# A change to a kernel

A Trainium2 kernel in raw Bass. Each change is traced through the code before it is run; then its result is given, and at the end why.

## The inputs

From the reference program:

~~~python
D_MODEL = 1024
BATCH = 1
SEQ = 1024
DEPTH = 1
DEC_BATCH = 8
DEC_SEQ = 4
PAST_LEN = 512
PAGE_SIZE = 128
N_META = 16
MIX_WIDTH = D_MODEL
POOL_WIDTH = MIX_WIDTH // 2
POOL_WINDOWS = (2, 4, 8, 16)
POOL_GROUP = POOL_WIDTH // len(POOL_WINDOWS)
POOL_HIST = max(POOL_WINDOWS) - 1
ATTN_WIDTH = MIX_WIDTH - POOL_WIDTH
HEAD_DIM = 64
N_HEADS = ATTN_WIDTH // HEAD_DIM
SB_BLOCK = 128
SB_BIAS_HI = -2.0
SB_BIAS_LO = -9.0
N_GROUPS = 4
EXPERTS_PER_GROUP = 8
N_EXPERTS = N_GROUPS * EXPERTS_PER_GROUP
TOP_K = 2
D_EXPERT = D_MODEL // 2
MOE_BLOCK = 64
EPS = 1e-6
kernel_name = 'hymba_pool_stickbreak_hmoe_step'
_drawn_inputs = setup_inputs
def setup_inputs(seed: int = 0) -> dict:
    key = jax.random.key(seed)
    ks = jax.random.split(key, 24)
    f32 = jnp.float32
    n_pages = PAST_LEN // PAGE_SIZE
    n_used = DEC_BATCH * n_pages
    n_phys = n_used + n_used // 4
    nrm = lambda k, shape, s: jax.random.normal(k, shape, f32) * s
    page_table = jax.random.permutation(ks[5], n_phys)[:n_used].reshape(DEC_BATCH, n_pages).astype(jnp.int32)
    sb_bias = jnp.broadcast_to(jnp.linspace(SB_BIAS_HI, SB_BIAS_LO, N_HEADS, dtype=f32), (DEPTH, N_HEADS)) + nrm(ks[20], (DEPTH, N_HEADS), 0.05)
    return {
        'x_prompt': nrm(ks[0], (BATCH, SEQ, D_MODEL), 1.0),
        'x_sample': nrm(ks[1], (DEC_BATCH, DEC_SEQ, D_MODEL), 1.0),
        'cache_k': nrm(ks[2], (DEPTH, n_phys, PAGE_SIZE, N_HEADS, HEAD_DIM), 1.0),
        'cache_v': nrm(ks[3], (DEPTH, n_phys, PAGE_SIZE, N_HEADS, HEAD_DIM), 1.0),
        'state_pool': nrm(ks[4], (DEPTH, DEC_BATCH, POOL_HIST, POOL_WIDTH), 1.0),
        'page_table': page_table,
        'meta_tokens': nrm(ks[6], (N_META, D_MODEL), 1.0),
        'norm_mix': 1.0 + nrm(ks[7], (DEPTH, D_MODEL), 0.02),
        'w_in': nrm(ks[8], (DEPTH, D_MODEL, POOL_WIDTH + 3 * ATTN_WIDTH), D_MODEL ** -0.5),
        'g_q': 1.0 + nrm(ks[9], (DEPTH, HEAD_DIM), 0.02),
        'g_k': 1.0 + nrm(ks[10], (DEPTH, HEAD_DIM), 0.02),
        'sb_bias': sb_bias,
        'w_pool': nrm(ks[11], (DEPTH, len(POOL_WINDOWS), POOL_GROUP, POOL_GROUP), POOL_GROUP ** -0.5),
        'pool_scale': 1.0 + nrm(ks[12], (DEPTH, POOL_WIDTH), 0.02),
        'w_out': nrm(ks[13], (DEPTH, MIX_WIDTH, D_MODEL), MIX_WIDTH ** -0.5),
        'norm_ffn': 1.0 + nrm(ks[14], (DEPTH, D_MODEL), 0.02),
        'w_group': nrm(ks[15], (DEPTH, D_MODEL, N_GROUPS), D_MODEL ** -0.5),
        'w_expert': nrm(ks[16], (DEPTH, D_MODEL, N_EXPERTS), D_MODEL ** -0.5),
        'w_gate': nrm(ks[17], (DEPTH, N_EXPERTS, D_MODEL, D_EXPERT), D_MODEL ** -0.5),
        'w_up': nrm(ks[18], (DEPTH, N_EXPERTS, D_MODEL, D_EXPERT), D_MODEL ** -0.5),
        'w_down': nrm(ks[19], (DEPTH, N_EXPERTS, D_EXPERT, D_MODEL), D_EXPERT ** -0.5),
    }
def setup_inputs(seed=0):
    import zlib
    import numpy as np
    out = dict(_drawn_inputs(seed))
    spreads = {}
    factors = {'g_q': 23.775, 'pool_scale': 2.938, 'norm_ffn': 3.341}
    for name, (base, spread) in spreads.items():
        noise = np.random.default_rng([zlib.crc32(name.encode()), seed]).standard_normal(out[name].shape)
        drawn = base * np.exp(spread * noise) if base else spread * noise
        out[name] = __import__('jax').numpy.asarray(drawn.astype(out[name].dtype))
    for name, factor in factors.items():
        out[name] = (out[name] * factor).astype(out[name].dtype)
    return out
~~~

## The kernel

This version passes the check below. Parts that the changes do not touch are left out, as marked.

~~~python
import math
import concourse.bass as bass
from concourse import mybir
F32 = mybir.dt.float32
F32R = mybir.dt.float32r
I32 = mybir.dt.int32
U32 = mybir.dt.uint32
ACT = mybir.ActivationFunctionType
ALU = mybir.AluOpType
AXX = mybir.AxisListType.X
P = 128
D = 1024
KT = D // P
SEQ, META = 1024, 16
TP = SEQ + META
DB, DS = 8, 4
# ... lines 17 to 20 left out
LAST = NT - 1
TAILP = TP - P * LAST
H, HD = 8, 64
HP = H // 2
PW = 512
AW = H * HD
# ... lines 27 to 29 left out
PAST, PAGE = 512, 128
NPG = PAST // PAGE
EPS = 1e-6
CG = 256
NK = TP
SQ = 4
# ... lines 36 to 68 left out
def hybrid_step(nc, x_prompt, x_sample, cache_k, cache_v, state_pool, page_table, meta_tokens,
# ... lines 70 to 74 left out
    def place(name, shape, dtype, at):
        size = 4
        for n in shape[1:]:
            size *= n
        size = -(-size // 32) * 32
        assert base <= at and at + size <= end, (name, at, size, end)
        return nc.alloc_sbuf_tensor_at(name, shape, dtype, offset=at), at + size
    at_x = base
    xh, at = place("xh", [P, KT, T], F32R, at_x)
    xl, at_w = place("xl", [P, KT, T], F32R, at)
    w_raw, w_hi, w_lo = [], [], []
    at = at_w
    for i in range(2):
        for lst, nm, dt in ((w_raw, "w_raw", F32), (w_hi, "w_hi", F32R), (w_lo, "w_lo", F32R)):
            tns, at = place(f"{nm}{i}", [P, KT, CG], dt, at)
            lst.append(tns)
    at_q = at
    cat, at = place("cat", [P, LAST, 2, KT, P], F32R, at_x)
    cat_tail, at = place("cat_tail", [P, 2, KT, ROWS[-1]], F32R, at)
# ... lines 94 to 100 left out
    vv, at_m = place("vv", [P, NT, AW], F32, at)
    xt = []
    at = at_m
# ... lines 104 to 109 left out
    for i in range(2):
        tns, at = place(f"sq{i}", [P, CG], F32, at)
        sq.append(tns)
    for i in range(NKN):
        tns, at = place(f"kn{i}", [P, CG], F32, at)
# ... lines 115 to 133 left out
    smp_mask, at = place("smp_mask", [P, DB // SQ, ROWS[-1]], F32, at)
# ... lines 135 to 140 left out
    pt_sb, at = place("pt_sb", [1, DB * NPG], I32, at)
    at_u = at
    u_ext, at = place("u_ext", [P, NG, 16 + TP], F32, at_m)
    es, at = place("es", [P, NG, DB, 20], F32, at)
    d_tail, at = place("d_tail", [P, NG, ROWS[-1]], F32, at)
    wsmall = []
    for i in range(2):
        tns, at = place(f"wsmall{i}", [P, DB, 20], F32, at)
        wsmall.append(tns)
    assert at <= at_c
    wsum, at = [], at_u
    for i in range(2):
        tns, at = place(f"wsum{i}", [P, 16 + TP], F32, at)
        wsum.append(tns)
    NVS = 4
    v_up = [place(f"v_up{i}", [P, AW], F32, at_u + 4 * AW * i)[0] for i in range(NVS)]
    unseen, at = place("unseen", [P, NK], F32, at_w)
    qz, at = place("qz", [P, HP, DB, 32], F32, at)
    dv_tail, at = place("dv_tail", [TAILP, AW], F32, at)
    o_sb, at = place("o_sb", [P, AW], F32, at)
    NARROW = 4 * P
    keep, qT_sum, at_keep, at_sum = [], [], [], []
    for i in range(2):
        at_keep.append(at)
        tns, at = place(f"keep{i}", [P, 2 * NK], F32, at)
        keep.append(tns)
    for i in range(2):
        at_sum.append(at)
        tns, at = place(f"qsum{i}", [P, 2, NT, P], F32, at)
        qT_sum.append(tns)
    assert at <= at_q, (at, at_q)
    smp_keep, at = place("smp_keep", [P, NKS + 1], F32, at_keep[0] + 8 * NARROW)
    assert at <= at_keep[1]
    smp_w, at = place("smp_w", [P, NKS], F32, at_keep[1] + 8 * NARROW)
    assert at <= at_sum[0]
    smp_wT, at = place("smp_wT", [P, NPG + 1, P], F32, at_sum[0] + 4 * NARROW)
    assert at <= at_sum[1]
    slot = 4 * PAGE * SQ * NPG
    at_k = [at_u, at_m + 512]
    pgk = [place(f"pgk{i}", [PAGE, SQ, NPG, P], F32, at_k[i])[0] for i in range(2)]
    pgv = [place("pgv0", [PAGE, SQ, AW], F32, at_m + 512 + slot)[0], vv[:, NPG:NPG + SQ, :]]
    assert at_m + 512 + 2 * slot <= at_m + 4 * NG * (16 + TP) and NARROW == P * NPG
    kTs = [x[:, :, NARROW:NARROW + PAST] for x in (qT, kT)]
    w_r, at = place("w_r", [P, KT, NGRP + NE], F32, at_u + 4 * D)
    lg, at_b = place("lg", [P, NT, NGRP + NE], F32, at)
    xmid, at_e = place("xmid", [P, NT, D], F32, at_q)
# ... lines 187 to 196 stand in the diff
            tns, at = place(f"{nm}{n}", [P, KT, OCOLS[n][1]], F32R, at)
            lst.append(tns)
    assert at <= at_q
    assert at_m + 512 + 2 * w_part <= at_c and at_e + 2 * w_part <= at_m + 512
    size = 4 * KT * F
    at_cat, at_wo, at_xm = [[at + size * j for j in range(n)] for at, n in ((at_x, 4), (at_w, 3), (at_q, 3))]
    at_ring = [at_cat[0], at_cat[1], at_xm[0], at_cat[2], at_xm[1]] + at_wo + [at_cat[3], at_xm[2]]
    NWS = len(at_ring)
    w_ring = [place(f"w_ring{n}", [P, KT, F], F32, at)[0] for n, at in enumerate(at_ring)]
    assert 3 * size == 6 * 8 * KT * P
    assert at_w + 3 * size <= at_q and at_q + 3 * size <= at_e + size
    xg, xeT, yo = [], [], []
    at = at_e + size
    for i in range(2):
        tns, at = place(f"xg{i}", [P, D], F32, at)
        xg.append(tns)
    at_x2 = at
    for i in range(2):
        tns, at = place(f"xeT{i}", [P, KT, CAP], F32, at)
        xeT.append(tns)
    at_a = at
    assert at_a + 6400 <= at_ss
    at = at_c
    for i in range(2):
        tns, at = place(f"yo{i}", [CAP, D], F32, at)
        yo.append(tns)
    zrow, _ = place("zrow", [CAP, D], F32, at_c)
    hT, at = place("hT", [P, FT, CAP], F32, at_u)
    sgl, at = place("sgl", [CAP, F], F32, at)
    hid, at = place("hid", [CAP, F], F32, at)
    gffn, at = place("gffn", [P, D], F32, at_u)
    nT = [place(f"nT{i}", [P, KT, P], F32, at_e + 4 * D * i)[0] for i in range(2)]
    junk2, at = place("junk2", [P, D], F32, at_e + 8 * D)
    assert at <= at_e + size
    def table(at, limit, shapes):
        found = []
        for nm, shape, dt in shapes:
            tns, at = place(nm, shape, dt, at)
            found.append(tns)
        assert at <= limit, (at, limit)
        return found
# ... lines 238 to 240 left out
    (before, ones, io_row, io4, io8, jt, tok, prow, gmx, goh, gex, gw, oh, mx, gt, rk, tr, rsum, eb, bsum) = table(at_a, at_ss, (
        ("before", [P, P], F32), ("ones", [P, P], F32), ("io_row", [P, P], F32), ("io4", [P, NGRP], F32),
        ("io8", [P, EPG], F32), ("jt", [P, OVMAX], F32), ("tok", [P, NT], F32), ("prow", [P, 1], F32), ("gmx", [P, NT], F32),
        ("goh", [P, NT, NGRP], F32), ("gex", [P, NT, NGRP], F32), ("gw", [P, NT], F32), ("oh", [P, 2, NT, EPG], F32),
        ("mx", [P, 2, NT], F32), ("gt", [P, 2, NT], F32), ("rk", [P, 2, NT], F32), ("tr", [P, 2, NT], F32),
        ("rsum", [P, NT], F32), ("eb", [P, NT, NE], F32), ("bsum", [P, NT, NE], F32)))
# ... lines 247 to 259 left out
    def proj_ps(s):
        return bank[:, 2 + s % 4, 0:CG]
# ... lines 262 to 301 left out
    NSG = DB // SQ
    NKEY = NSG * HP
# ... lines 304 to 306 left out
    def smp_turn(g):
        return key_turn(HP * g + HP - 1) + 2
    TURNED, SUMMED, SUMMED_2, O_TURNED = 2, 3, 5, 6
# ... lines 310 to 318 left out
    for i in range(NU + 2):
        for k in range(NKEY):
            if i == key_turn(k):
                ring += [(("keys", k, j), "act" if j % 2 == 0 else "dve") for j in range(SQ)]
        for g in range(NSG):
            if i == smp_turn(g) + TURNED:
                ring += [(("weights", g, j), "act") for j in range(2)]
            if i == smp_turn(g) + O_TURNED:
# ... lines 327 to 333 left out
    def turned(*what):
        return ring_at[what] + 1
    def copied(*what):
        return freed_by(ring_at[what])[1]
    def smp_out(part, g, rows):
        lo = TAILP + SQ * DS * g
        return cat_tail[rows, part, HP:KT, lo:lo + SQ * DS].rearrange("p c (b j) -> p b c j", j=DS)
    SMP_STEP = P - 2 * DS
    def smp_in(n, half, rows):
        v = bank[rows, 4 + n % 2, 0:HP * SMP_STEP].rearrange("p (c n) -> p c n", n=SMP_STEP)
        wide = bank[rows, 4 + n % 2, :].rearrange("p (c b e) -> p b c e", c=HP, e=32)
        return wide[:, 0:SQ, :, DS * half:DS * half + DS]
# ... lines 346 to 399 left out
    s_t = sem("banks_transposed")
# ... lines 401 to 404 left out
    s_avs = sem("sample_values_summed")
# ... lines 406 to 412 left out
    s_wold = [sem(f"w_out_loaded{n}") for n in range(NO)]
    s_woh = sem("w_out_hi_ready")
    s_wol = sem("w_out_lo_ready")
# ... lines 416 to 420 left out
    s_zr = sem("zero_rows_ready")
# ... lines 422 to 459 left out
    s_pool = sem("pool_chain")
# ... lines 461 to 482 left out
    def tile_done(t):
        return wsteps.index((NO - 1, t)) + 1
# ... lines 485 to 501 left out
    k_scr = nc.dram_tensor("k_scr", [DB, NPG, PAGE, AW], F32).ap()
    v_scr = nc.dram_tensor("v_scr", [DB, NPG, PAGE, AW], F32).ap()
# ... lines 504 to 538 left out
    def weights_of(b, i, j):
        w = w_ring[slot_of(b, i, j)][:, :, :]
        return w if j < 2 else w.rearrange("p (f a) n -> p f (a n)", a=KT // FT)
# ... lines 542 to 565 left out
    with nc.allow_non_contiguous_dma(reason="small vectors and broadcasts"), blk as block:
        @block.sync
        def _(sp):
# ... lines 569 to 581 left out
            def load_w(n):
                kind, half = order[n]
                c = first_col[kind] + half * CG
# ... lines 585 to 587 left out
                sp.dma_start(w_raw[n % 2][:, :, :], w_in_v[:, :, c:c + CG]).then_inc(s_wld[n % 2], 16)
            def copy_page(n):
                src, dst = ((cache_k, k_scr), (cache_v, v_scr))[n // (DB * NPG)]
                b, j = n // NPG % DB, n % NPG
                page = sp.value_load(pt_sb[0:1, b * NPG + j:b * NPG + j + 1], min_val=0, max_val=cache_k.shape[0] - 1)
# ... lines 593 to 615 left out
            for s in range(NS):
# ... lines 617 to 626 left out
                if kind == "v":
                    sp.wait_ge(s_v, s + 1)
                    sp.dma_start(v_all[row0(t):row0(t) + r, half * CG:half * CG + CG],
                                 vv[0:r, t, half * CG:half * CG + CG]).then_inc(s_vst, 16)
                elif kind == "k":
                    m = s - NV
                    sp.wait_ge(s_kn, m + 1)
                    sp.dma_start(k_all[row0(t):row0(t) + r, half * CG:half * CG + CG],
# ... lines 635 to 648 left out
                if s >= NV:
                    while pages < min(2 * DB * NPG, 2 * (s - NV + 1)):
# ... lines 651 to 656 left out
            sp.wait_ge(s_cp, 16 * 2 * DB * NPG)
            def load_keys(k):
                g, hp = k // HP, k % HP
                if k >= 2:
                    sp.wait_ge(s_t, turned("keys", k - 2, SQ - 1))
                for b in range(SQ):
                    src = k_scr[SQ * g + b].rearrange("j p f -> p j f")[:, :, P * hp:P * hp + P]
                    sp.dma_start(pgk[k % 2][:, b, :, :], src).then_inc(s_kld[k % 2], 16)
            def load_values(n):
                g, c = n // NPG, n % NPG
                if n >= 2:
                    sp.wait_ge(s_avs, SQ * (n - 1))
                src = v_scr[SQ * g:SQ * g + SQ, c].rearrange("b p f -> p b f")
                sp.dma_start(pgv[n % 2][:, :, :], src).then_inc(s_vld[n % 2], 16)
            sp.wait_ge(s_uscr, 16)
            sp.dma_start(pool_s[:, HIST - DS:HIST, :],
                         u_scr.rearrange("(b s) w -> b s w", s=DS)).then_inc(s_ust, 16)
            sp.wait_ge(s_d, NG)
            load_keys(0)
            sp.wait_ge(s_pm, NUS)
            load_keys(1)
            load_values(0)
            for k in range(2, 4):
                load_keys(k)
            sp.wait_ge(s_ava, NARROW_FROM)
            sp.wait_ge(s_avb, NARROW_FROM)
            load_values(1)
            for k in range(4, NKEY):
                load_keys(k)
            sp.wait_ge(s_t, turned("keys", NKEY - 1, SQ - 1))
            for n in range(2, NPG):
                load_values(n)
            def load_w_out(n):
                lo, cols = OCOLS[n]
                sp.dma_start(wo_raw[n][:, :, :], w_out_v[:, :, lo:lo + cols]).then_inc(s_wold[n], 16)
            sp.wait_ge(s_cst2, 16 * NCONST)
            sp.wait_ge(s_ust, 48)
            load_w_out(0)
            for n in range(NPG, NSG * NPG):
                load_values(n)
            sp.wait_ge(s_ava, NU)
            sp.wait_ge(s_avb, NU)
            load_w_out(1)
            for t in tiles:
                lo = P * t - META
                if t == 0:
                    sp.dma_start(xmid[0:META, 0, :], meta_tokens).then_inc(s_xr[t], 16)
                    sp.dma_start(xmid[META:P, 0, :], x_prompt[0, 0:P - META, :]).then_inc(s_xr[t], 16)
                elif t < LAST:
                    sp.dma_start(xmid[:, t, :], x_prompt[0, lo:lo + P, :]).then_inc(s_xr[t], 32)
                else:
                    sp.dma_start(xmid[0:TAILP, t, :], x_prompt[0, lo:SEQ, :]).then_inc(s_xr[t], 16)
# ... lines 709 to 715 stand in the diff
            sp.dma_start(w_r[:, :, 0:NGRP], w_group.rearrange("(p kt) e -> p kt e", p=P)).then_inc(s_wr, 16)
            sp.dma_start(w_r[:, :, NGRP:NGRP + NE], w_expert.rearrange("(p kt) e -> p kt e", p=P)).then_inc(s_wr, 16)
            def load_half(j, e, b, i, half):
                part = (gate_v, up_v, down_v)[j][slice(e, e + 1) if type(e) is int else bass.ds(e, 1)].rearrange("a p k f -> (a p) k f")
                dst = weights_of(b, i, j)
                h = dst.shape[1] // 2
                k = slice(h * half, h * half + h)
                sp.dma_start(dst[:, k, :], part[:, k, :]).then_inc(s_wl[slot_of(b, i, j)][half], 16)
            def load_part(q):
                b, j = parts[q]
                for half in range(2):
                    free_part(q, half)
                    load_half(j, b, b, b % 2, half)
            def free_part(q, half):
                if q >= NWS:
                    b, j = parts[q - NWS]
                    sp.wait_ge(s_dp if j == 2 else s_gp, used(b, half))
            def load_pair(q):
                for half in range(2):
                    for p in (q, q + 1):
                        b, j = parts[p]
                        free_part(p, half)
                        load_half(j, b, b, b % 2, half)
            def load_further(e, b, i):
                sp.wait_ge(s_gp, 8 * b - 8)
                for half in range(2):
                    for j in range(2):
                        load_half(j, e, b, i, half)
                sp.wait_ge(s_dp, 8 * b - 8)
                for half in range(2):
                    load_half(2, e, b, i, half)
            sp.wait_ge(s_zr, 2)
            sp.dma_start(n_scr[T:NY, :], zrow[:, :]).then_inc(s_yst, 16)
            sp.dma_start(y_all[T:NY, :], zrow[:, :]).then_inc(s_yst, 16)
            for t in range(NT):
                r = ROWS[t]
                if t == LAST:
                    sp.wait_ge(s_wo, len(wsteps))
                    load_part(5)
                sp.wait_ge(s_n2, t + 1)
                sp.dma_start(n_scr[row0(t):row0(t) + r, :], xg[t % 2][0:r, :]).then_inc(s_nst[t % 2], 16)
# ... lines 757 to 792 left out
        def _(pool):
# ... lines 794 to 818 left out
            pool.wait_ge(s_xT, NT)
            for i in range(NKN):
                pool.wait_ge(s_kst[i], 16 * len([m for m in range(2 * NT) if m % NKN == i]))
            chain.link(pool.memset(u_ext[:, :, 0:16], 0.0))
            pool.memset(es[:, :, :, 0:1], 0.0).then_inc(s_pad, 1)
            pool.wait_ge(s_pr, ends[6])
            pool.wait_ge(s_wlo, 7)
            chain.link(pool.memset(unseen[:, :], 0.0))
            pool.affine_select(out=unseen[:, NK - P:NK], in_=unseen[:, NK - P:NK], compare_op=ALU.is_gt, fill=1.0,
                               base=0, pattern=[[-1, P]], channel_multiplier=1).then_inc(s_unseen, 1)
            pool.memset(qz[:, :, :, :], 0.0).then_inc(s_pad, 1)
            v_step(LAST)
            pool.wait_ge(s_dv, NT)
            pool.wait_ge(s_mask, 2)
            def diff(g):
                w = WINDOWS[g]
                pool.wait_ge(s_uc, u_copies(3 * g + 2))
                pool.wait_ge(s_ut, g + 1)
                src, n = u_ext[:, g, :], 1
                srcs = es[:, g, :, :]
                k = 0
                while n < w:
                    dst, dsts = wsum[k % 2], wsmall[k % 2]
                    chain.done(pool.tensor_tensor(dst[:, 2 * n - 1:16 + TP], src[:, 2 * n - 1:16 + TP],
                                                  src[:, n - 1:16 + TP - n], ALU.add))
                    chain.done(pool.tensor_tensor(dsts[:, :, 2 * n - 1 + 1:20], srcs[:, :, 2 * n - 1 + 1:20],
                                                  srcs[:, :, n:20 - n], ALU.add))
                    chain.settle()
                    src, srcs, n, k = dst, dsts, 2 * n, k + 1
                u, lo = u_ext[:, g, 16:16 + TP], PIECES[2][0]
                sums = src[:, 16:16 + TP]
                tail = d_tail[:, g, TAILP:TAILP + TS].rearrange("p (b j) -> p b j", j=DS)
                chain.done(pool.tensor_tensor(sums[:, 0:w - 1], sums[:, 0:w - 1], rcnt[:, 0:w - 1], ALU.mult))
                chain.done(pool.tensor_scalar(sums[:, w - 1:TP], sums[:, w - 1:TP], 1.0 / w, None, ALU.mult))
                chain.done(pool.tensor_scalar(tail, srcs[:, :, 16:20], 1.0 / w, None, ALU.mult))
                chain.settle()
                chain.done(pool.tensor_tensor(d_tail[:, g, 0:TAILP], sums[:, lo:TP], u[:, lo:TP], ALU.subtract))
                chain.done(pool.tensor_tensor(tail, tail, es[:, g, :, 16:20], ALU.subtract))
                chain.settle()
                pool.tensor_tensor(u[:, 0:lo], sums[:, 0:lo], u[:, 0:lo], ALU.subtract).then_inc(s_d, 1)
                pool.wait_ge(s_d, g + 1)
# ... lines 860 to 865 stand in the diff
            chain.link(pool.memset(ones[:, :], 1.0))
            chain.link(pool.memset(before[:, :], 1.0))
            chain.link(pool.affine_select(out=before[:, :], in_=before[:, :], compare_op=ALU.is_gt, fill=0.0,
                                          base=0, pattern=[[1, P]], channel_multiplier=-1))
            for out, pattern, first, mult in ((tok[:, :], [[P, NT]], -T, 1), (io4[:, :], [[1, NGRP]], -NGRP, 0),
                                              (io8[:, :], [[1, EPG]], -EPG, 0), (io_row[:, :], [[1, P]], 0, 0),
                                              (jt[:, :], [[CAP, OVMAX]], CAP, 0)):
                chain.link(pool.iota(out, pattern, base=first, channel_multiplier=mult,
                                     allow_small_or_imprecise_dtypes=True))
            pool.iota(prow[:, :], [[0, 1]], base=T, channel_multiplier=1,
                      allow_small_or_imprecise_dtypes=True).then_inc(s_tbl, 1)
            def rows_named(b, further):
                return (tab[:, b:b + 1] if b < NE else further[b % 2][:, 0:1]).bitcast(U32)
            def gather(b):
                i = b % 2
                pool.wait_ge(s_ix, 1 if b < NE else b - NE + 2)
                if b >= 2:
                    pool.wait_ge(s_xt, b - 1)
                pool.indirect_dma_start(out=xg[i][0:CAP, :], out_offset=None, in_=n_scr,
                                        in_offset=bass.IndirectOffsetOnAxis(ap=rows_named(b, gidx), axis=0),
                                        bounds_check=T - 1, oob_is_err=False).then_inc(s_gl[i], 16)
            def scatter(b):
                pool.wait_ge(s_ya, b + 1)
                pool.wait_ge(s_yd, b + 1)
                if b >= NE:
                    pool.wait_ge(s_sx2, b - NE + 1)
                pool.indirect_dma_start(out=y_all,
                                        out_offset=bass.IndirectOffsetOnAxis(ap=rows_named(b, sidx), axis=0),
                                        in_=yo[b % 2][:, :], in_offset=None, compute_op=ALU.add,
                                        bounds_check=NY - 1).then_inc(s_sc, 16)
            def moved(b):
                if b < NE - 3 or b >= NE:
                    pool.wait_ge(s_gl[(b + 3) % 2], 16 * ((b + 3) // 2 + 1))
                pool.wait_ge(s_sc, 16 * (b + 1))
            for i in range(2):
                pool.wait_ge(s_nst[i], 16 * len(range(i, NT, 2)))
            pool.wait_ge(s_yst, 16 * (NT + 2))
            for b in range(3):
                gather(b)
            for b in range(NE - 1):
                if b + 3 < NE:
# ... lines 907 to 924 left out
        def _(act):
# ... lines 926 to 957 left out
            for s in range(NS + 4):
# ... lines 959 to 963 left out
                if s < NV:
# ... lines 965 to 967 left out
                    act.activation(vv[0:r, t, half * CG:half * CG + CG], proj_ps(s)[0:r, :], ACT.Copy).then_inc(s_v, 1)
# ... lines 969 to 989 left out
            def keep_head(u, a):
# ... lines 991 to 996 left out
                if u >= 2:
                    act.wait_ge(s_t, turned("sum", u - 2, len(groups(u - 2)) - 1))
# ... lines 999 to 1038 left out
            def keep_past(g):
                act.wait_ge(s_zp, HP * SQ * (g + 1))
# ... lines 1041 to 1044 left out
            def copy_keys(k, j):
                n = ring_at["keys", k, j]
                act.wait_ge(s_t, turned("keys", k, j))
                if k >= 2:
                    act.wait_ge(s_zp, SQ * (k - 1))
                act.activation(kTs[k % 2][:, j, :], bank[:, 4 + n % 2, :], ACT.Copy).then_inc(s_te, 1)
            def copy_sample_weights(g):
                for j in range(2):
                    n = ring_at["weights", g, j]
                    act.wait_ge(s_t, turned("weights", g, j))
                    if g >= 1:
                        act.wait_ge(s_avs, SQ * NPG * g)
                    if j == 0:
                        act.activation(smp_wT[:, 0:NPG, :], t_ps(n), ACT.Copy).then_inc(s_te, 1)
                    else:
                        act.activation(smp_wT[0:ROWS[-1], NPG, :], t_ps(n)[0:ROWS[-1], 0, :], ACT.Copy).then_inc(s_te, 1)
            def copy_sample_o(g):
                act.wait_ge(s_avs, SQ * NPG * (g + 1))
                if g >= 1:
                    act.wait_ge(s_t, turned("smp", g - 1))
                act.activation(o_sb[:, :], o_smp_ps, ACT.Copy).then_inc(s_os, 1)
            def hi_sample(g):
                n = ring_at["smp", g]
                act.wait_ge(s_t, turned("smp", g))
                for half in range(2):
                    rows = slice(64 * half, 64 * half + 64)
                    last = act.activation(smp_out(HI, g, rows), smp_in(n, half, rows), ACT.Copy)
                last.then_inc(s_osh, 1)
            def pooling_hi(n):
                act.wait_ge(s_cst2, 16 * NCONST)
                act.wait_ge(s_pm, pool_count(n))
                for g, piece in pool_slots[n]:
                    src = pool_ps(g, piece)
                    if piece < 2:
                        last = act.activation(cat[:, 4 * piece:4 * piece + 4, HI, g, :], src.rearrange("p (t n) -> p t n", n=P),
                                              ACT.Copy, scale=pscale[:, g:g + 1])
                    else:
                        last = act.activation(cat_tail[:, HI, g, :], src[:, 0:ROWS[-1]], ACT.Copy, scale=pscale[:, g:g + 1])
                last.then_inc(s_ph, 1)
            def copy_sums(u):
                for j, group in enumerate(groups(u)):
                    n = ring_at["sum", u, j]
                    act.wait_ge(s_t, turned("sum", u, j))
                    if u == 0:
                        act.wait_ge(s_pr, NS + NUS)
                    if j == 0 and u >= 2:
                        act.wait_ge(s_ava, u - 1)
                        act.wait_ge(s_avb, u - 1)
                    a, c, many = group[0]
                    keys = P if c < LAST else TAILP
                    src = t_ps(n)[0:keys, 0:many * len(group), :]
                    dst = qT_sum[u % 2][0:keys, a, c:c + many, :]
                    if len(group) == 2:
                        src = src.rearrange("p (a c) n -> p a c n", a=2)
                        dst = qT_sum[u % 2][0:keys, :, c:c + many, :]
                    act.activation(dst, src, ACT.Identity, bias=one_col[0:keys, 0:1], scale=-1.0).then_inc(s_te, 1)
            def hi_o(t):
                act.wait_ge(s_ava, last_unit(t) + 1)
                act.wait_ge(s_avb, last_unit(t) + 1)
                r = P if t < LAST else TAILP
                act.activation(cat_tile(HI, t)[:, HP:KT, 0:r], o_ps(t)[:, :, 0:r], ACT.Copy).then_inc(s_oh, 1)
# ... lines 1106 to 1112 stand in the diff
                act.activation(wo_hi[n][:, :, :], wo_raw[n][:, :, :], ACT.Copy).then_inc(s_woh, 1)
            for i in range(NU + 3):
                for g in range(NSG):
                    if i == key_turn(HP * g) + 2:
                        keep_new(g)
                    if i == smp_turn(g):
                        keep_past(g)
                if 0 < i < NU:
                    keep_head(i, 0)
                for k in range(NKEY):
                    if i == key_turn(k):
                        copy_keys(k, 0)
                if 0 < i < NU:
                    keep_head(i, 1)
                for k in range(NKEY):
                    if i == key_turn(k):
                        copy_keys(k, 2)
                for g in range(NSG):
                    if i == smp_turn(g) + TURNED:
                        copy_sample_weights(g)
                    if i == smp_turn(g) + O_TURNED:
                        hi_sample(g)
                if 1 <= i <= NU:
                    copy_sums(i - 1)
                if 2 <= i < NU + 2 and i - 2 == last_unit(units[i - 2][0]):
                    hi_o(units[i - 2][0])
                if pool_slot(i) is not None:
                    pooling_hi(pool_slot(i))
# ... lines 1141 to 1147 stand in the diff
            def exps(q):
                lo, hi = BATCHES[q]
                act.wait_ge(s_gx, 2 * q + 1)
                act.activation(gex[:, lo:hi, :], gex[:, lo:hi, :], ACT.Exp).then_inc(s_ge, 1)
                act.wait_ge(s_gx, 2 * q + 2)
                act.activation(gt[:, 1, lo:hi], gt[:, 1, lo:hi], ACT.Exp).then_inc(s_ge, 1)
            for t in range(NT + 1):
                if t >= 1:
                    i, r = t - 1, ROWS[t - 1]
                    act.wait_ge(s_n2T, i + 1)
                    if i >= 2:
                        act.wait_ge(s_lgp, i - 1)
                    act.activation(nT[i % 2][:, :, 0:r], norm_ps(i)[:, :, 0:r], ACT.Copy).then_inc(s_n2c, 1)
                if t < NT:
                    r, c = ROWS[t], slice(t % 2, t % 2 + 1)
                    act.wait_ge(s_xm, tile_done(t))
                    if t >= 1:
                        act.wait_ge(s_ssq2, t)
                    act.activation(junk2[0:r, :], xmid[0:r, t, :], ACT.Square, accum_out=ss[0:r, c]).then_inc(s_ssq2, 1)
                    act.wait_ge(s_ms2, t + 1)
                    act.activation(rs[0:r, c], ss[0:r, c], ACT.Sqrt).then_inc(s_rms2, 1)
                if t == 5:
                    exps(0)
                if t == LAST:
                    exps(1)
            exps(2)
            def block_left(b, i):
                act.wait_ge(s_xt, b + 1)
                since(act, s_gp, 8 * b - 8)
                act.activation(xeT[i][:, 0:KT // 2, :], xT_ps[:, 0:KT // 2, 0:CAP], ACT.Copy).then_inc(s_xe, 1)
            def silu(b, i):
                act.wait_ge(s_gp, 8 * b + 8)
                since(act, s_h, b)
                act.activation(sgl[:, :], gate_ps(i), ACT.Silu).then_inc(s_si, 1)
            def copy_hidden(b):
                act.wait_ge(s_hT, b + 1)
                since(act, s_dp, 8 * b)
                act.activation(hT[:, :, :], hT_ps, ACT.Copy).then_inc(s_hl, 1)
            def left_rows(b, i):
                act.wait_ge(s_dp, 8 * b + 8)
                since(act, s_sc, 16 * b - 16)
# ... lines 1189 to 1216 left out
        def _(dve):
# ... lines 1218 to 1291 left out
            for g in range(NSG):
                chain.link(dve.tensor_scalar(pflt[:, 3:4], pflt[:, 1:2], float(DS), float(TAILP + DS * SQ * g), ALU.mult, ALU.add))
# ... lines 1294 to 1342 left out
            def sample_weights(g):
# ... lines 1344 to 1351 left out
                if g >= 1:
                    dve.wait_ge(s_t, turned("weights", g - 1, 1))
                dve.tensor_tensor(smp_w[:, :], smp_keep[:, 1:NKS + 1], smp_keep[:, 0:NKS], ALU.subtract).then_inc(s_am, 1)
            def copy_keys(k, j):
                n = ring_at["keys", k, j]
                dve.wait_ge(s_t, turned("keys", k, j))
                if k >= 2:
                    dve.wait_ge(s_zp, SQ * (k - 1))
                dve.tensor_copy(kTs[k % 2][:, j, :], bank[:, 4 + n % 2, :]).then_inc(s_td, 1)
            def lo_sample(g):
                n = ring_at["smp", g]
                dve.wait_ge(s_osh, g + 1)
                for half in range(2):
                    rows = slice(64 * half, 64 * half + 64)
                    last = dve.tensor_tensor(smp_out(LO, g, rows), smp_in(n, half, rows),
                                             smp_out(HI, g, rows).bitcast(F32), ALU.subtract)
                    if half == 0:
                        chain.link(last)
                last.then_inc(s_td, 1)
            def lo_o(t):
                r = P if t < LAST else TAILP
                dve.wait_ge(s_oh, tiles.index(t) + 1)
                dve.tensor_tensor(cat_tile(LO, t)[:, HP:KT, 0:r], o_ps(t)[:, :, 0:r],
                                  cat_tile(HI, t)[:, HP:KT, 0:r].bitcast(F32), ALU.subtract).then_inc(s_ol, 1)
            def split_out_lo(n):
                dve.wait_ge(s_woh, n + 1)
                dve.tensor_tensor(wo_lo[n][:, :, :], wo_raw[n][:, :, :], wo_hi[n][:, :, :].bitcast(F32),
                                  ALU.subtract).then_inc(s_wol, 1)
            for i in range(NU + 3):
                if pool_slot(i - 1) is not None:
                    pool_lo(pool_slot(i - 1))
                if i == SPREAD:
                    spread_queries()
                for k in range(NKEY):
                    if i == key_turn(k):
                        copy_keys(k, 1)
                if i < NU:
                    multiply(i, 0)
                for k in range(NKEY):
                    if i == key_turn(k):
                        copy_keys(k, 3)
                if i < NU:
                    multiply(i, 1)
                for g in range(NSG):
                    if i == smp_turn(g):
                        sample_weights(g)
                    if i == smp_turn(g) + O_TURNED:
# ... lines 1399 to 1405 stand in the diff
            def over(ap, n):
                return ap.rearrange("p (x a) -> p x a", x=1).to_broadcast([ap.shape[0], n, ap.shape[1]])
            def first_best(out, best, least, values, steps_, tiles_, n):
                chain.link(dve.reduce_max(best, values, axis=AXX))
                chain.link(dve.tensor_tensor(out, values, wide(best, n), ALU.is_equal))
                chain.link(dve.tensor_tensor(out, out, over(steps_[:, :], tiles_), ALU.mult))
                chain.link(dve.tensor_reduce(least, out, axis=AXX, op=ALU.min))
                chain.link(dve.tensor_tensor(out, over(steps_[:, :], tiles_), wide(least, n), ALU.is_equal))
            def by_group(ap):
                return ap.rearrange("p t (g x) -> p t g x", x=1).to_broadcast([P, ap.shape[1], NGRP, EPG])
            def by_expert(ap):
                return ap.rearrange("p t (x e) -> p t x e", x=1).to_broadcast([P, ap.shape[1], NGRP, EPG])
            def mark(q):
                lo, hi = BATCHES[q]
                ts, n = slice(lo, hi), hi - lo
                if q == 0:
                    dve.wait_ge(s_tbl, 1)
                dve.wait_ge(s_lg, hi)
                group = goh[:, ts, :]
                first_best(group, gmx[:, ts], rsum[:, ts], lg[:, ts, 0:NGRP], io4, n, NGRP)
                dve.tensor_tensor(gex[:, ts, :], lg[:, ts, 0:NGRP], wide(gmx[:, ts], NGRP), ALU.subtract).then_inc(s_gx, 1)
                chain.link(dve.tensor_tensor(tmp32[:, 0:n, :].rearrange("p t (g e) -> p t g e", g=NGRP),
                                             lg[:, ts, NGRP:NGRP + NE].rearrange("p t (g e) -> p t g e", g=NGRP),
                                             by_group(group), ALU.mult))
                chain.link(dve.reduce_sum(le[:, 0:n, :], tmp32[:, 0:n, :].rearrange("p t (g e) -> p t e g", g=NGRP), axis=AXX))
                first_best(oh[:, 0, ts, :], mx[:, 0, ts], rsum[:, ts], le[:, 0:n, :], io8, n, EPG)
                chain.link(dve.scalar_tensor_tensor(out=le[:, 0:n, :], in0=oh[:, 0, ts, :], scalar=-3.0e38, in1=le[:, 0:n, :],
                                                    op0=ALU.mult, op1=ALU.add))
                first_best(oh[:, 1, ts, :], mx[:, 1, ts], rsum[:, ts], le[:, 0:n, :], io8, n, EPG)
                dve.tensor_tensor(gt[:, 1, ts], mx[:, 1, ts], mx[:, 0, ts], ALU.subtract).then_inc(s_gx, 1)
                for k in range(2):
                    chain.done(dve.tensor_tensor(ek[:, k, 0:n, :].rearrange("p t (g e) -> p t g e", g=NGRP),
                                                 by_expert(oh[:, k, ts, :]), by_group(group), ALU.mult))
                chain.settle()
                last = dve.tensor_tensor(eb[:, ts, :], ek[:, 0, 0:n, :], ek[:, 1, 0:n, :], ALU.add)
                for t in range(lo, min(hi, LAST)):
                    chain.link(last)
                    if t == 0:
                        last = dve.tensor_copy(bsum[:, 1, :], eb[:, 0, :])
                    else:
                        last = dve.tensor_tensor(bsum[:, t + 1, :], bsum[:, t, :], eb[:, t, :], ALU.add)
# ... lines 1447 to 1491 left out
            for s, (n, t) in enumerate(wsteps):
# ... lines 1493 to 1501 left out
                if n == NO - 1:
# ... lines 1503 to 1533 left out
            def block_right(b, i):
                dve.wait_ge(s_xt, b + 1)
                since(dve, s_gp, 8 * b - 8)
                dve.tensor_copy(xeT[i][:, KT // 2:KT, :], xT_ps[:, KT // 2:KT, 0:CAP]).then_inc(s_xc, 1)
# ... lines 1538 to 1618 left out
        def _(pe):
            def transpose_x(t):
# ... lines 1621 to 1627 left out
                for k in range(KT):
# ... lines 1629 to 1637 left out
            def project(s):
# ... lines 1639 to 1647 left out
                for k in range(KT):
                    for j, (a, b) in enumerate(((xh, w_hi), (xh, w_lo), (xl, w_hi))):
                        last = pe.matmul(proj_ps(s)[0:r, :], a[:, k, row0(t):row0(t) + r], b[n % 2][:, k, :],
                                         start=(k == 0 and j == 0), stop=(k == KT - 1 and j == 2))
# ... lines 1652 to 1680 left out
            def project_u(i):
# ... lines 1682 to 1692 left out
                for k in range(KT):
                    for j, (a, b) in enumerate(((w_hi, xh), (w_hi, xl), (w_lo, xh))):
                        last = pe.matmul(wide_ps(s)[:, 0:cols], a[n % 2][:, k, c:c + P], b[:, k, lo:lo + cols],
                                         start=(k == 0 and j == 0), stop=(k == KT - 1 and j == 2))
# ... lines 1697 to 1742 left out
            def past_keys(k):
                hp = k % HP
                pe.wait_ge(s_kld[k % 2], 16 * SQ * (k // 2 + 1))
                for b in range(SQ):
                    n = ring_at["keys", k, b]
                    free_bank(n)
                    for j in range(NPG):
                        last = pe.transpose(t_ps(n)[:, j, :], pgk[k % 2][:, b, j, :], ident[:, :])
                    last.then_inc(s_t, 1)
            def new_scores(g):
# ... lines 1753 to 1756 left out
                for hp in range(HP):
                    last = pe.matmul(z_new_ps, qz[:, hp, SQ * g:SQ * g + SQ, :].rearrange("p b e -> p (b e)"),
                                     kT[:, hp, row0(LAST):T], start=(hp == 0), stop=(hp == HP - 1))
                last.then_inc(s_zn, 1)
            def past_scores(k):
                g, hp = k // HP, k % HP
                pe.wait_ge(s_te, copied("keys", k, SQ - 2))
                pe.wait_ge(s_td, copied("keys", k, SQ - 1))
                if hp == 0 and g >= 1:
                    pe.wait_ge(s_sgp, g)
                for b in range(SQ):
                    rows = slice(32 * b, 32 * b + 32)
                    pe.matmul(z_past_ps[rows, :], qz[:, hp, SQ * g + b, :], kTs[k % 2][:, b, :],
                              start=(hp == 0), stop=(hp == HP - 1)).then_inc(s_zp, 1)
            def transpose_sample(g):
# ... lines 1772 to 1774 left out
                for c in range(NPG):
                    last = pe.transpose(t_ps(n)[:, c, :], smp_w[:, P * c:P * c + P], ident[:, :])
                last.then_inc(s_t, 1)
                n = ring_at["weights", g, 1]
                free_bank(n)
                pe.transpose(t_ps(n)[0:ROWS[-1], 0, :], smp_w[:, PAST:NKS], ident[:, :]).then_inc(s_t, 1)
            def sum_sample(g, pages):
                if 0 in pages:
# ... lines 1783 to 1785 left out
                    pe.matmul(o_smp_ps, smp_wT[0:ROWS[-1], NPG, :], vv[0:ROWS[-1], LAST, :], start=True, stop=False)
                for c in pages:
                    n = NPG * g + c
                    pe.wait_ge(s_vld[n % 2], 16 * (n // 2 + 1))
                    for b in range(SQ):
                        rows = slice(32 * b, 32 * b + 32)
                        pe.matmul(o_smp_ps[rows, :], smp_wT[:, c, rows], pgv[n % 2][:, b, :],
                                  start=False, stop=(c == NPG - 1)).then_inc(s_avs, 1)
            def transpose_sample_o(g):
# ... lines 1795 to 1800 left out
                last.then_inc(s_t, 1)
            def transpose_sums(u, js):
                for j, group in enumerate(groups(u)):
                    if j in js:
# ... lines 1805 to 1808 left out
                        for a, c, many in group:
                            for i in range(c, c + many):
                                keys = P if i < LAST else TAILP
                                last = pe.transpose(t_ps(n)[0:keys, k, :], keep_of(u, a)[:, P * i:P * i + keys],
                                                    ident[:, :])
                                k += 1
                        last.then_inc(s_t, 1)
            def sum_values(u, part):
# ... lines 1817 to 1830 left out
                for c, keys in (ch[0:half], ch[half:])[part]:
# ... lines 1832 to 1836 left out
                    for p, a, h in pairs:
                        rows = slice(64 * a, 64 * a + 64)
                        head = 2 * p + a
                        v = (dv_tail if c == LAST else vv[:, c, :])[0:keys, HD * head:HD * head + HD]
                        if u != TAIL:
                            x, n = qT_sum[u % 2][0:keys, a, c, :], P
                        else:
                            x, n = qT_sum[u % 2][0:keys, h // 4, c, 32 * (h % 4):32 * (h % 4) + TAILP], TAILP
# ... lines 1845 to 1848 left out
            def out_product(s):
                n, t = wsteps[s]
                r = ROWS[t]
                if s == 0:
                    pe.wait_ge(s_sg, 2 * NU)
                    pe.wait_ge(s_td, copied("smp", NSG - 1))
# ... lines 1855 to 1857 left out
                if s == [m for m, _ in wsteps].index(n):
                    pe.wait_ge(s_woh, n + 1)
                    pe.wait_ge(s_wol, n + 1)
                if bank_free(s):
                    pe.wait_ge(s_xm, bank_free(s))
                for k in range(KT):
                    for j, (a, b) in enumerate(((HI, wo_hi), (HI, wo_lo), (LO, wo_hi))):
                        last = pe.matmul(out_ps(s)[0:r, :], cat_tile(a, t)[:, k, 0:r], b[n][:, k, :],
                                         start=(k == 0 and j == 0), stop=(k == KT - 1 and j == 2))
# ... lines 1867 to 1876 left out
            for i in range(NU + 2):
                if 0 < i < NU:
                    scores(i)
                for k in range(NKEY):
# ... lines 1881 to 1886 left out
                for g in range(NSG):
                    if i == smp_turn(g) + TURNED:
                        transpose_sample(g)
                    if i == smp_turn(g) + SUMMED:
                        sum_sample(g, (0, 1))
                    if i == smp_turn(g) + SUMMED_2:
                        sum_sample(g, (2, 3))
                    if i == smp_turn(g) + O_TURNED:
# ... lines 1895 to 1907 left out
            def logits(t):
# ... lines 1909 to 1914 left out
                for k in range(KT):
                    last = pe.matmul(logit_ps(t)[0:r, :], nT[t % 2][:, k, 0:r], w_r[:, k, :],
                                     start=(k == 0), stop=(k == KT - 1))
                last.then_inc(s_lgp, 1)
            def transpose_norm(t):
# ... lines 1920 to 1923 left out
                for k in range(KT):
# ... lines 1925 to 1950 left out
            for s in range(2, len(wsteps)):
# ... lines 1952 to 1955 left out
                if n == NO - 1 and t >= 1:
# ... lines 1957 to 1968 left out
            def transpose_block(b, i, gathered):
# ... lines 1970 to 1973 left out
                for k in range(KT):
# ... lines 1975 to 1978 left out
            def gate_up_product(b, i, half):
# ... lines 1980 to 1986 left out
                for k in range(KT // 2 * half, KT // 2 * (half + 1)):
                    first, ends = k == 0, k == KT - 1
# ... lines 1989 to 2091 left out
~~~

## The check

Each version is built for the chip and then run in the instruction-level simulator with its race detector on. The run must end, and the outputs must be finite and agree with the reference within bounds. A version can fail by a data race, a semaphore race, a deadlock, NaN or inf, wrong values, a read of memory that it has not written, or a refusal by the build. The simulator fills memory that was never written with NaN and refuses most reads of bytes that still belong to an earlier tile.

## Change 1, to the kernel above

~~~diff
--- before.py
+++ after.py
@@ -187,10 +187,10 @@
     w_part = 4 * KT * CG
     OCOLS = [(0, CG), (CG, 2 * CG), (3 * CG, CG)]
     NO = len(OCOLS)
-    at_o = [at_m + 512, at_e, at_m + 512]
+    at_o = [at_m + 512, at_e, at_m + 512 + w_part]
     wo_raw = [place(f"wo_raw{n}", [P, KT, OCOLS[n][1]], F32, at_o[n])[0] for n in range(NO)]
-    wo_hi = [place("wo_hi0", [P, KT, CG], F32R, at_m + 512 + w_part)[0]]
-    wo_lo = [place("wo_lo0", [P, KT, CG], F32R, at_u)[0]]
+    wo_hi = [place("wo_hi0", [P, KT, CG], F32R, at_u)[0]]
+    wo_lo = [place("wo_lo0", [P, KT, CG], F32R, at_o[0])[0]]
     at = at_w
     for n in range(1, NO):
         for lst, nm in ((wo_hi, "wo_hi"), (wo_lo, "wo_lo")):
@@ -709,7 +709,7 @@
                     sp.dma_start(xmid[TAILP:TAILP + TS, t, :],
                                  x_sample.rearrange("b s d -> (b s) d")).then_inc(s_xr[t], 16)
                 if t == tiles[1]:
-                    sp.wait_ge(s_wol, 1)
+                    sp.wait_ge(s_avs, SQ * NPG * NSG)
                     load_w_out(2)
             sp.wait_ge(s_wo, NT)
             sp.dma_start(gffn[:, :], norm_ffn.to_broadcast([P, D])).then_inc(s_wr, 16)
@@ -860,6 +860,7 @@
             for g in range(NG):
                 diff(g)
             pool.wait_ge(s_wo, NT)
+            pool.wait_ge(s_wol, NO)
             pool.memset(lg[:, LAST, :], 0.0).then_inc(s_zr, 1)
             pool.memset(zrow[:, :], 0.0).then_inc(s_zr, 1)
             pool.wait_ge(s_zr, 2)
@@ -1106,7 +1107,7 @@
             def split_out_hi(n):
                 act.wait_ge(s_wold[n], 16)
                 if n == 0:
-                    act.wait_ge(s_avs, SQ * NPG * NSG)
+                    act.wait_ge(s_t, turned("keys", NKEY - 1, SQ - 1))
                 elif n == 1:
                     act.wait_ge(s_ava, NU)
                     act.wait_ge(s_avb, NU)
@@ -1141,7 +1142,7 @@
                 for g in range(NSG):
                     if i == smp_turn(g) + SUMMED_2:
                         copy_sample_o(g)
-                if i == smp_turn(NSG - 1) + O_TURNED:
+                if i == smp_turn(NSG - 1) + 2:
                     split_out_hi(0)
             for n in range(1, NO):
                 split_out_hi(n)
@@ -1399,7 +1400,7 @@
                         lo_sample(g)
                 if 2 <= i < NU + 2 and i - 2 == last_unit(units[i - 2][0]):
                     lo_o(units[i - 2][0])
-                if i == smp_turn(NSG - 1) + O_TURNED:
+                if i == smp_turn(NSG - 1) + 2:
                     split_out_lo(0)
             def wide(ap, n):
                 return ap.rearrange("p (a x) -> p a x", x=1).to_broadcast([ap.shape[0], ap.shape[1], n])
~~~

### Trace

**Step 1. The hunks.**
- Layout: `wo_raw2` moves to `at_m + 512 + w_part`, `wo_hi0` to `at_u`, `wo_lo0` to `at_o[0]`, the bytes of `wo_raw0`.
- SP: before `load_w_out(2)`, `s_wol >= 1` becomes `s_avs >= SQ * NPG * NSG`.
- Pool: a new wait `s_wol >= NO` before the memsets and tables.
- ACT `split_out_hi(0)`: its `s_avs` wait becomes a wait on `s_t` for the last key transpose.
- ACT and DVE: the first split moves from `smp_turn(NSG - 1) + 6` to `+ 2`.

**Step 2. Byte map.** `w_part = 4*8*256 = 8192`. `slot = 4*128*4*4 = 8192`. `u_ext` takes 4*4*1056 = 16896 bytes from `at_m`, taking NG as the four windows.
- `at_m+512 .. 8704`: `pgk1`, then `wo_raw0`, then `wo_lo0`.
- `at_m+8704 .. 16896`: `pgv0`, then `wo_raw2`.
- `at_u .. +8192`: `pgk0`, then `wo_hi0`.

The end at `at_m+16896` is covered by the kept assertion `at_m + 512 + 2 * w_part <= at_c`. No region grows. `wo_raw1` stays at `at_e`, ending by `at_m+512`.

**Step 3. Does `wo_raw0` land on live keys?** SP issues `load_w_out(0)` after `turned("keys", NKEY - 1, SQ - 1)`. NKEY is 8, and keys 7 is the last user of `pgk[1]`. Its transposes carry `s_t`, and matmuls complete in program order, so the reads are over. This load's address and order did not change.

**Step 4. Does `wo_hi0` at `at_u` overwrite live data?** `pgk[0]` is last filled by keys 6, whose four banks are transposed before those of keys 7. ACT waits for `turned("keys", 7, 3)`, so every read of `pgk0` is complete. The DMA writes landed earlier, because `past_keys` waits `s_kld` in full multiples of 64 (4 DMAs of 16). `wsum` and `v_up` also lie here; `load_keys(0)` already replaced them after `s_d >= NG`. The dropped `s_avs >= 32` guarded `pgv0`, which `wo_hi0` no longer touches.

**Step 5. Is `wo_lo0` over `wo_raw0` safe?** The DVE instruction reads `wo_raw[0]` and `wo_hi[0]` and writes `wo_lo[0]` at the same bytes as its first input. All three are `[P, 8, 256]` of 4-byte elements, so element i is read at the address where it is written. A two-source fp32 `tensor_tensor` runs at 1x; the Trainium skill on VectorE states that the split-halves mode exists for single-source ops only. There is no displaced overlap. The other reader of `wo_raw0` is ACT's copy, and DVE starts after `dve.wait_ge(s_woh, n + 1)`, which that copy increments on completion. The DMA is ordered through `s_wold[0] >= 16` and then `s_woh`. The output is still declared F32R and written by a compute engine, so the matmul operand is produced as before.

**Step 6. Who overwrites `wo_lo0` before the n = 0 products end?** The old `wo_raw2` load would have; it now goes 8192 bytes higher. At `at_u`, `gffn`, `w_r` and `lg` come after `s_wo >= NT` on SP or Pool. That wait protected the old `wo_lo0` at `at_u`, and the same products read `wo_hi0`. The increment lines of `s_wo` and the `wsteps` list are left out; the shown test `index(n)` and `tile_done` fit an order with n = 0 first.

**Step 7. Is `wo_raw2` over `pgv0` ordered?** `pgv[0]` serves n = 0, 2, 4, 6. Each n gives four increments of `s_avs`, on the matmuls themselves, so eight pages give 32. `s_avs >= 4*4*2 = 32` covers page 6, whose last read makes 28. Page loads landed because PE waited on `s_vld`. Old `wo_hi0` no longer occupies this place. The dropped `s_wol >= 1` protected the old `wo_raw0`, which `wo_raw2` no longer covers.

**Step 8. Can later data hit `wo_raw2` too early?** Its readers are ACT's hi copy and DVE's lo subtraction for n = 2. The tables at `at_a`, and perhaps `xg` or `xeT`, may share these bytes, since `xg` begins at `at_e + 16384`. Pool writes tables after `s_wo >= NT`, which alone would not order them with split 2. The added `pool.wait_ge(s_wol, NO)` does: DVE's third subtraction follows ACT's third copy through `s_woh >= 3`. The per-tile writer of `xg` is left out, but tile t needs its n = 2 product, and that product waits `s_woh >= 3` and `s_wol >= 3`. The same chain covers `xeT`.

**Step 9. Can the Pool wait deadlock?** Split 2 needs `s_wold[2]`, thus `s_avs >= 32`, and `s_woh >= 3`. SP's preceding waits are `s_ava` and `s_avb` at NU. None needs `s_zr` or `s_tbl`, which Pool raises later. DVE first waits for `s_tbl` in `mark(0)`, after logits that already need n = 2 products. Those lines on DVE between the loop and `mark` are partly omitted. No printed cycle exists.

**Step 10. Can the earlier split deadlock?** ACT at S + 2, with S = `smp_turn(1)`, waits for `s_wold[0]`. SP reaches that load after `load_values(2)` and `load_values(3)`, needing `s_avs >= 4` and `>= 8`. Those increments come from `sum_sample(0, (0, 1))` at `smp_turn(0) + 3`. The body of `key_turn` is left out; with one turn per key, S is `smp_turn(0) + 4`, so S + 2 is `smp_turn(0) + 6`, past the sum. That sum needs ACT's weight copy at `smp_turn(0) + 2`, also earlier. A spacing of half a turn would still give +4.

SP also waits `s_cst2` and `s_ust >= 48`. Pooling on ACT waits for the former; the final `s_ust` DMA is issued before the keys. SP's `load_values(4)` follows `load_w_out(0)`, so ACT never waits on group 1 values here. The removed wait for 32 would have needed `sum_sample(1, ...)` at S + 3 and S + 5.

**Step 11. ACT against DVE in that turn.** ACT runs `copy_sample_weights(1)` before the split, and it needs DVE's `sample_weights(1)` of turn S. `keep_head(i, ...)` and `copy_sums(i - 1)` also precede it and rest on work of turn i or earlier. DVE places `split_out_lo(0)` at the end of its turn, after both `multiply` calls. `sum_sample` and the transposes on PE need neither `s_woh` nor `s_wol`. Bank ring entries are untouched, because the splits raise only `s_woh` and `s_wol`, and the counts 1, 2, 3 remain in order.

**Step 12. Weighing.** Every moved buffer has a matching wait. The riskiest new access is the in-place `wo_lo0` write over `wo_raw0`, closed by `dve.wait_ge(s_woh, n + 1)`. Next is `wo_raw2` against the tables, closed by `pool.wait_ge(s_wol, NO)`. The remaining doubt is in omitted lines, chiefly the turn spacing and late users of `at_m`. The forecast is a pass.

Verdict before the run: it passes the check (chance of passing: 88 in 100).

### Result

The version passed the check. It also gave the right result on a Trainium2 chip.

## Why change 1 passed

A near version failed with a data race:

~~~text
RaceCondition: Single-core race (core 0)
WRITE(ones_164) without proper synchronization with prior op READ(wo_raw2_126) which is Activation instruction #391, but this WRITE is only synchronized with Activation instructions through #389.
Prior Instruction I-3790 : ACT Activation wait:S[w_out_loaded2]>=16 out=[dt.float32r@wo_hi2_131_set:[[2048, 128], [1, 2048]]] in=[dt.float32@wo_raw2_126_set:[[2048, 128], [1, 2048]], 0, 1, 0] func=ActivationFunctionType.Copy  update:S[w_out_hi_ready]++1
Current Instruction I-1985 :  PL Memset wait:S[zero_rows_ready]>=2 out=[dt.float32@ones_164_set:[[128, 128], [1, 128]]] mode=Const constant=1065353216  update:S[pool_chain]++1
~~~

From that version to this one:

~~~diff
--- before.py
+++ after.py
@@ -861,4 +861,5 @@
                 diff(g)
             pool.wait_ge(s_wo, NT)
+            pool.wait_ge(s_wol, NO)
             pool.memset(lg[:, LAST, :], 0.0).then_inc(s_zr, 1)
             pool.memset(zrow[:, :], 0.0).then_inc(s_zr, 1)
~~~

The most fragile place is the second 8192-byte part after `at_m + 512`. The starting kernel kept `wo_hi0` there. Its readers are DVE's first subtraction and the n = 0 output products, so `pool.wait_ge(s_wo, NT)` likely ordered the Pool tables behind it. The `s_wo` increments themselves are left out.

The change puts `wo_raw2` there. Its readers are ACT's copy and DVE's subtraction for n = 2, which the n = 0 products do not wait for. The near version, with only `s_wo >= NT`, lets Pool reach `memset(ones)` too early. The message names the pair: `WRITE(ones_164)` against `READ(wo_raw2_126)` by Activation #391, with Pool synchronized only through #389.

The added `pool.wait_ge(s_wol, NO)` closes both reads. `split_out_lo(2)` makes the third increment of `s_wol` after `dve.wait_ge(s_woh, n + 1)`, and `s_woh` reaches 3 only when ACT's third copy completes.

The deciding rule comes from the code and the message: a write over reused bytes must be ordered behind every reader of the current occupant. The engines run in parallel and synchronize only through semaphores, as the Trainium skill's architecture page states. That this version passed on the chip agrees; the near version on a chip: not run.

The trace in hindsight. The forecast was right. Step 8 decided it: it said `s_wo >= NT` "alone would not order them with split 2" and named the wait and the `s_woh` link that do. That is the near version's race. Step 2's "taking NG as the four windows" was a guess, step 6 rested on the left-out `wsteps` list and `s_wo` increments, and step 10 on the left-out `key_turn` body. The pass and the chip result settle that this version does not hang on the earlier split. The near version's message settles step 8's "may share these bytes" for `ones`. The in-place `wo_lo0` write gave right results on the chip.

To carry over. When a buffer moves onto bytes that a later stage reuses, list the new occupant's last readers on every engine and check that the later writer's wait covers them, since the old wait may cover only the former occupant's readers.
